# A change to a kernel

A Trainium2 kernel in Tile for eight cores. Each change is traced through the code before it is run; then its result is given, and at the end why.

## The inputs

From the reference program:

~~~python
D_MODEL = 2048
BATCH = 1
SEQ = 256
DEPTH = 2
CHUNK = 64
N_EVEN = (DEPTH + 1) // 2
N_ODD = DEPTH // 2
NORM_EPS = 1e-6
RWKV_WIDTH = D_MODEL // 2
RWKV_HEAD = 64
RWKV_HEADS = RWKV_WIDTH // RWKV_HEAD
DECAY_LORA = max(32, int(round(1.8 * D_MODEL ** 0.5 / 32)) * 32)
AAA_LORA = max(32, int(round(1.8 * D_MODEL ** 0.5 / 32)) * 32)
GATE_LORA = max(32, int(round(0.6 * D_MODEL ** 0.8 / 32)) * 32)
RWKV_LN_EPS = 64e-5
RWKV_PROJ = 3 * RWKV_WIDTH + DECAY_LORA + AAA_LORA + GATE_LORA
SSM_WIDTH = D_MODEL // 2
SSM_HEAD = 64
SSM_HEADS = SSM_WIDTH // SSM_HEAD
SSM_STATE = 128
SSM_GROUPS = 2
SSM_CONV = 4
SSM_CONV_CH = SSM_WIDTH + 2 * SSM_GROUPS * SSM_STATE
SSM_PROJ = SSM_WIDTH + SSM_CONV_CH + SSM_HEADS
IN_AB = RWKV_PROJ + SSM_PROJ
MIX_AB = RWKV_WIDTH + SSM_WIDTH
ATT_HEADS = 16
ATT_HEAD = D_MODEL // ATT_HEADS
LEFT_CHUNKS = 8
BAND = (LEFT_CHUNKS + 1) * CHUNK
REL_PAST_CLIP = 256
REL_FUTURE = CHUNK - 1
REL_BUCKETS = REL_PAST_CLIP + REL_FUTURE + 1
~~~

The reference program's inputs, by name, type and shape, before any split over the cores:

~~~text
x: bfloat16 [1, 256, 2048]
norm_g: bfloat16 [2, 4, 2048]
w_in_ab: bfloat16 [1, 2048, 6096]
rwkv_mu: bfloat16 [1, 3520]
rwkv_w0: bfloat16 [1, 1024]
rwkv_w2: bfloat16 [1, 96, 1024]
rwkv_a0: bfloat16 [1, 1024]
rwkv_a2: bfloat16 [1, 96, 1024]
rwkv_g2: bfloat16 [1, 256, 1024]
rwkv_k_k: bfloat16 [1, 1024]
rwkv_k_a: bfloat16 [1, 1024]
rwkv_r_k: bfloat16 [1, 16, 64]
rwkv_ln_w: bfloat16 [1, 1024]
rwkv_ln_b: bfloat16 [1, 1024]
ssm_conv_w: bfloat16 [1, 4, 1536]
ssm_conv_b: bfloat16 [1, 1536]
ssm_dt_bias: bfloat16 [1, 16]
ssm_A_log: bfloat16 [1, 16]
ssm_D: bfloat16 [1, 16]
ssm_norm_w: bfloat16 [1, 1024]
w_out_ab: bfloat16 [1, 2048, 2048]
w_qkv: bfloat16 [1, 2048, 6144]
attn_rel_bias: bfloat16 [1, 16, 320]
w_out_c: bfloat16 [1, 2048, 2048]
ffn_w_gate: bfloat16 [2, 2048, 5632]
ffn_w_up: bfloat16 [2, 2048, 5632]
ffn_w_down: bfloat16 [2, 5632, 2048]
~~~

## The kernel

This version passes the check below. Parts that the changes do not touch are left out, as marked.

~~~python
import numpy as np
import ml_dtypes
from concourse import mybir, bass
BF = mybir.dt.bfloat16
F32 = mybir.dt.float32
AF = mybir.ActivationFunctionType
OP = mybir.AluOpType
AX = mybir.AxisListType
RANKS = ("core_a", "core_b", "hbm")
EXPC = float(np.exp(-0.5))
def input_shard_spec():
    vec = (None, RANKS)
# ... lines 13 to 22 left out
def _consts():
# ... lines 24 to 28 left out
    same = (p // 64 == f // 64)
# ... lines 30 to 33 left out
    pt, ft = p % 64, f % 64
# ... lines 35 to 55 left out
    f0 = {"mcol": cols}
    f0["gm"] = (p // 64 == np.arange(8)[None, :] // 4)
    return bf0, bf, f0, f32
def _pack(d, dt):
    out, at, n = [], {}, 0
    for k, v in d.items():
        v = np.asarray(v, dtype=np.float32)
        at[k] = (n, v.shape[1])
        n += v.shape[1]
        out.append(v)
    return np.ascontiguousarray(np.concatenate(out, axis=1)).astype(dt), at
def kernel(tc, ins, outs):
    nc = tc.nc
    V, S, G, TE, SP = nc.vector, nc.scalar, nc.gpsimd, nc.tensor, nc.sync
    out = outs[0]
    x = ins["x"]
    pid = nc.partition_id()
    tabs = {}
    for nm, d, dt in zip(("b0", "b1", "f0", "f1"), _consts(), (ml_dtypes.bfloat16, ml_dtypes.bfloat16, np.float32, np.float32)):
        arr, at = _pack(d, dt)
        tabs[nm] = (arr, at, nc.inline_tensor(arr, name="table_" + nm))
    def mm(o, l, r, start=True, stop=True):
        return TE.matmul(o, lhsT=l, rhs=r, start=start, stop=stop)
    def rsq(o, i, eps, scale=1.0):
        S.activation(o, i, AF.Ln, bias=CF("mcol")[:, eps:eps + 1], scale=scale)
        S.activation(o, o, AF.Exp, scale=-0.5)
    def bc(ap, axis, shape):
        return ap.unsqueeze(axis).to_broadcast(shape)
    from contextlib import ExitStack
    es = ExitStack()
    with es:
        wp = es.enter_context(tc.sbuf_pool(name="wp", bufs=1))
# ... lines 88 to 105 stand in the diff
        dnw = wp.tile([128, 6, 2048], BF, name="dn", tag="dn")
        tb = {nm: T([128, tabs[nm][0].shape[1]], BF if nm[0] == "b" else F32, "tb" + nm) for nm in tabs}
        def C(k):
            nm = next(n for n in tabs if k in tabs[n][1])
            a, n = tabs[nm][1][k]
            return tb[nm][:, a:a + n]
# ... lines 112 to 119 left out
        gcol = T([128, 8, 16], F32, "gcol")
# ... lines 121 to 123 left out
        def wload(o, i):
            d = SP.dma_start(out=o, in_=i)
            n = pace[0]
            if len(wdma) >= n:
                tc.add_manual_dep(d.ins, wdma[-n].ins.name,
                                  mybir.DependencyInfo(mybir.DependencyClass.Sync, mybir.DependencyReason.DATA),
                                  reason="pace weight loads")
            wdma.append(d)
        def load_gu(tiles, l, hfs=(0, 1)):
            g = ins["ffn_w_gate"][l].rearrange("(k p) f -> p k f", p=128)
            u = ins["ffn_w_up"][l].rearrange("(k p) f -> p k f", p=128)
            for a, b, pieces in ((0, 256, ((g, 0, 0, 256), (u, 640, 0, 256))),
                                 (256, 512, ((g, 256, 256, 256), (u, 896, 256, 256))),
                                 (512, 704, ((g, 512, 512, 128), (u, 1152, 512, 128), (g, 1280, 640, 64), (u, 1344, 640, 64)))):
                for w, d0, s0, n in pieces:
                    for hf in hfs:
                        wload(tiles[hf][:, :, d0:d0 + n], w[:, hf * 8:hf * 8 + 8, s0:s0 + n])
        def load_dn(tile, l):
            d = ins["ffn_w_down"][l]
            for k in range(5):
                wload(tile[:, k, :], d[k * 128:(k + 1) * 128, :])
            wload(tile[0:64, 5, :], d[640:704, :])
        shared_outs = [t[:] for t in agl + agn + rx + hbuf]
        cc = es.enter_context(tc.collective(replica_groups=[list(range(8))], shared_outs=shared_outs, sems=24))
        sem_at = [0]
        def send(dst, s, **kw):
            sem = cc.sems[sem_at[0]]
            sem_at[0] += 1
# ... lines 152 to 157 stand in the diff
        w2r = stp.tile([128, 2, 128], BF, name="w2r")
        w2p = stp.tile([128, 2, 128], BF, name="w2p")
        g2r = stp.tile([128, 2, 128], BF, name="g2r")
        g2p = stp.tile([128, 2, 128], BF, name="g2p")
        hvec = stp.tile([2, 4], BF, name="hvec")
# ... lines 163 to 166 left out
        rpa = stack.enter_context(tc.sbuf_pool(name="rpa", bufs=1))
        st0 = ExitStack()
        xp = st0.enter_context(tc.sbuf_pool(name="xp", bufs=1))
        win = xp.tile([128, 16, 768], BF, name="win")
        xt = xp.tile([128, 2, 2048], BF, name="xt")
        grow = xp.tile([128, 128], BF, name="grow")
# ... lines 173 to 197 stand in the diff
            G.dma_start(out=prow[row:row + n, j, c0:c0 + w], in_=ap)
        mu = ins["rwkv_mu"]
# ... lines 200 to 211 stand in the diff
        prow_dma(1, 7, ins["ssm_norm_w"][:, :])
# ... lines 213 to 221 stand in the diff
            G.dma_start(out=hvec[:, j:j + 1], in_=ins[n][:, :].rearrange("o h -> h o"))
        wab = ins["w_out_ab"][0]
        for j in range(2):
            wload(wout[:, j, :], wab[bass.ds(pid * 128 + 1024 * j, 128), :])
        load_gu(gu0, 0)
        load_dn(dnw, 0)
        ident = C("ident")
        mc = C("mcol")
        def PC(i):
            return pcol[:, i:i + 1]
        bones, bmean, cent = (stp.tile([128, 128], BF, name=n) for n in ("bones", "bmean", "cent"))
# ... lines 233 to 242 left out
        for t_, val in ((bones, 1.0), (bmean, 1.0 / 64)):
# ... lines 244 to 260 left out
        junk = [hT[:, h * 8:h * 8 + 8, :].rearrange("p b t -> p (b t)") for h in range(2)]
        ps = sm([128, 128], BF)
        TE.transpose(ps[:], grow[:], ident)
        V.tensor_copy(gcol[:].rearrange("p a b -> p (a b)"), ps[:])
        for h in range(2):
            S.activation(junk[h][:, 0:1024], xt[:, h, 0:1024], AF.Square, accum_out=ss[:, 2 * h:2 * h + 1])
            V.tensor_tensor_reduce(out=junk[h][:, 1024:2048], in0=xt[:, h, 1024:2048], in1=xt[:, h, 1024:2048], scale=1.0,
                                   scalar=0.0, op0=OP.mult, op1=OP.add, accum_out=ss[:, 2 * h + 1:2 * h + 2])
            V.tensor_add(rs0[:, h:h + 1], ss[:, 2 * h:2 * h + 1], ss[:, 2 * h + 1:2 * h + 2])
            rsq(rs0[:, h:h + 1], rs0[:, h:h + 1], 6, 1.0 / 2048)
# ... lines 271 to 284 stand in the diff
            if j == 0:
                V.tensor_copy(pcol[:, 16:22], ps[:, 0:6])
                V.tensor_add(pcol[:, 18:19], pcol[:, 18:19], pcol[:, 20:21])
                V.tensor_add(pcol[:, 19:20], pcol[:, 19:20], mc[:, 5:6])
                V.tensor_sub(pcol[:, 19:20], pcol[:, 19:20], pcol[:, 20:21])
            else:
                V.tensor_copy(pcol[:, 0:16], ps[:, 0:16])
                V.tensor_scalar(pcol[:, 22:25], pcol[:, 8:11], -1.0, 1.0, OP.mult, OP.add)
                V.tensor_scalar(pcol[:, 25:26], pcol[:, 3:4], -1.0, 1.0, OP.mult, OP.add)
                V.tensor_scalar(pcol[:, 26:28], pcol[:, 0:2], 40.0, None, OP.add)
        def sigmoid(o, i, bias=None, scale=1.0):
            S.activation(o, i, AF.Relu, bias=mc[:, 10:11] if bias is None else bias, scale=scale)
            S.activation(o, o, AF.Exp, bias=mc[:, 10:11], scale=-1.0)
            S.activation(o, o, AF.Ln, bias=mc[:, 8:9])
# ... lines 299 to 311 stand in the diff
        early = {}
        def R(name, shape=(128, 128), dt=F32):
            late_ = name.rstrip("01") in late_names or name in late_names
            return (rp[0] if late_ else rpa).tile(list(shape), dt, name=name, tag=name)
        rp = [None]
        ex = {n: R("ex_" + n, (128, 2, 2, 64), BF) for n in "abkv"}
        for n in "abkv":
            V.memset(ex[n][:], 0.0)
        def conv(dst, p, h, taps, bias):
            o = h * 128
            if bias is None:
                S.activation(dst[:], p[:, o:o + 128], AF.Copy, scale=taps[-1])
            else:
                S.activation(dst[:], p[:, o:o + 128], AF.Identity, scale=taps[-1], bias=bias)
            for d in range(1, len(taps)):
                s = d if h == 0 else 0
                V.scalar_tensor_tensor(dst[:, s:128], p[:, o + s - d:o + 128 - d], taps[-1 - d], dst[:, s:128], OP.mult, OP.add)
        waits = {}
        mq = {}
        def misc_stage(h):
            q = R(f"mq{h}")
            mq[h] = q
            conv(q, pin["misc"], h, [PC(16), PC(17), PC(18), PC(19)], PC(21))
            e = R("me")
            sigmoid(e[:], q[:], scale=mc[:, 0:1])
            c1, c2 = R("mc1"), R("mc2")
            V.tensor_scalar(c1[:], q[:], mc[:, 2:3], mc[:, 1:2], OP.mult, OP.add)
            V.tensor_scalar(c2[:], q[:], mc[:, 3:4], mc[:, 4:5], OP.mult, OP.add)
# ... lines 340 to 343 left out
        def dt_stage(h):
            ps = sm([128, 128])
# ... lines 346 to 348 left out
            S.activation(ab[:], ab[:], AF.Exp, scale=-1.0)
# ... lines 350 to 354 left out
        def shift1(h, n, i):
            o = R(f"q{n}{h}")
            conv(o, pin[n], h, [PC(8 + i), PC(22 + i)], None)
# ... lines 358 to 366 left out
        ps = sm([128, 2, 128])
        for j in range(2):
            mm(ps[:, j, :], C("perm"), w2r[:, j, :])
        V.tensor_copy(w2p[:], ps[:])
        ps = sm([128, 2, 128])
        pg = C("pg").rearrange("p (a j f) -> p a j f", a=2, j=2)
        for a in range(2):
            for j in range(2):
                mm(ps[:, a, :], pg[:, a, j, :], g2r[:, j, :], j == 0, j == 1)
        S.copy(g2p[:], ps[:])
# ... lines 377 to 380 left out
        def late_setup():
            ps = sm([128, 4])
# ... lines 383 to 386 left out
            V.tensor_scalar(hcol[:, 1:2], hcol[:, 1:2], -1.0, None, OP.mult)
            V.tensor_copy(gmc[:], C("gm")[:, bass.ds(pid, 1)])
            V.tensor_scalar(gsel[:], one[:], gmc[:], 0.25, OP.mult, OP.mult)
            V.tensor_sub(cent[:], ident, bmean[:])
        def res_setup(h):
            ps = sm([128, 16, 16], BF)
            for j in range(16):
                TE.transpose(ps[:, j, :], xo[h][:, j * 128:(j + 1) * 128], ident[0:16, 0:16])
            S.copy(xres[h][:], ps[:])
        def expand(n, h, a, b, op):
            for hd in range(2):
                rows = slice(hd * 64, hd * 64 + 64)
                av = a[rows, :].rearrange("p (c t) -> p c t", c=2)
                bv = b[rows, :].rearrange("p (c t) -> p c t", c=2)
# ... lines 401 to 407 stand in the diff
                q["k"] = shift1(1, "k", 1)
                q["r"] = shift1(1, "r", 0)
            k, r = q["k"], q["r"]
            kx = R("kx")
            V.tensor_scalar(kx[:], k[:], PC(2), None, OP.mult)
            sq = R("ksq", dt=BF)
            S.activation(sq[:], kx[:], AF.Square)
            ps2 = pa_([128, 2, 128])
            mm(ps2[:, 0, :], bones[:], sq[:])
            rn = R("rn")
            V.tensor_scalar(rn[:], ps2[:, 0, :], 1e-24, None, OP.max)
            S.activation(rn[:], rn[:], AF.Ln, scale=float(2 ** 24))
            S.activation(rn[:], rn[:], AF.Exp, scale=-0.5, bias=mc[:, 9:10])
            nk = R("nk")
            V.scalar_tensor_tensor(nk[:], kx[:], -1.0, rn[:], OP.mult, OP.mult)
            yield
            waits["l", h]()
            ps = pa_([128, 4, 128])
# ... lines 426 to 430 left out
            sigmoid(u[:], ps[:, 0, :], bias=PC(26))
            cu = R("cu")
            V.tensor_tensor_scan(cu[:], reset[:], u[:], 0.0, OP.mult, OP.add)
            a = R("a")
            sigmoid(a[:], ps[:, 1, :], bias=PC(27))
            cm = R("cm")
            V.tensor_sub(cm[:], cu[:], u[:])
            e0, e1, e2 = R("e0"), R(f"e1_{h}"), R("e2")
            S.activation(e0[:], cm[:], AF.Exp, scale=-EXPC)
            S.activation(e2[:], cu[:], AF.Exp, scale=EXPC)
            S.activation(e1[:], cu[:], AF.Exp, scale=-EXPC)
            gt = R(f"gt{h}")
            S.copy(gt[:], ps[:, 2, :])
            expand("a", h, nk, e0, OP.mult)
            kb = R("kb")
            V.scalar_tensor_tensor(kb[:], nk[:], -1.0, a[:], OP.mult, OP.mult)
            expand("b", h, kb, e2, OP.mult)
            kf = R("kf")
# ... lines 449 to 454 stand in the diff
            for hd in range(2):
                rows = slice(hd * 64, hd * 64 + 64)
                S.copy(ex["v"][rows, :, hd, :], v[rows, :].rearrange("p (c t) -> p c t", c=2))
            yield
            X = {n: [ex[n][:, c, :, :].rearrange("p h t -> p (h t)") for c in range(2)] for n in "abkv"}
            rc = [rt[:, c * 64:c * 64 + 64] for c in range(2)]
            ps = pa_([128, 2, 2, 128])
            for c in range(2):
                mm(ps[:, 0, c, :], X["b"][c], X["a"][c])
                mm(ps[:, 1, c, :], X["a"][c], X["b"][c])
            Dx, DA = R("Dx", (128, 2, 128), BF), R("DA", (128, 2, 3, 128), BF)
            V.tensor_tensor(Dx[:], ps[:, 0], bc(C("mx"), 1, [128, 2, 128]), OP.mult)
            ma = C("ma").rearrange("p (l f) -> p l f", l=3)
            V.tensor_tensor(DA[:, :, 0, :], ps[:, 1], bc(ma[:, 0, :], 1, [128, 2, 128]), OP.mult)
            yield
            VV = R("VV", (128, 2, 128), BF)
            psv = pa_([128, 2, 128])
            for c in range(2):
                mm(psv[:, c, :], Dx[:, c, :], DA[:, c, 0, :], True, False)
                mm(psv[:, c, :], ident, ident, False, True)
            S.copy(VV[:], psv[:])
            for c in range(2):
                V.tensor_tensor(DA[:, c, 1:3, :], bc(ps[:, 1, c, :], 1, [128, 2, 128]), ma[:, 1:3, :], OP.mult)
            pt = pa_([128, 2, 4, 128], BF)
            for c in range(2):
                for j, n in enumerate("abkv"):
                    TE.transpose(pt[:, c, j, :], X[n][c], ident)
            TK, RH = R("TK", (128, 2, 3, 128), BF), R("RH", (128, 2, 256), BF)
            S.copy(TK[:], pt[:, :, 1:4, :])
            V.tensor_copy(RH[:, :, 0:128], pt[:, :, 0, :])
            yield
            Y1 = R("Y1", (128, 2, 2, 128), BF)
            ps = pa_([128, 2, 2, 128])
            for c in range(2):
                mm(ps[:, 0, c, :], VV[:, c, :], Dx[:, c, :], True, False)
                mm(ps[:, 0, c, :], VV[:, c, :], ident, False, True)
                mm(ps[:, 1, c, :], Dx[:, c, :], VV[:, c, :], True, False)
                mm(ps[:, 1, c, :], ident, VV[:, c, :], False, True)
            V.tensor_copy(Y1[:, 0], ps[:, 0])
            S.copy(Y1[:, 1], ps[:, 1])
            ps = pa_([128, 512])
            pk = ps[:, 0:256].rearrange("p (c f) -> p c f", c=2)
            pr = ps[:, 256:512].rearrange("p (j c f) -> p j c f", j=2, c=2)
            for c in range(2):
                mm(pk[:, c, :], X["k"][c], X["a"][c])
                mm(pr[:, 0, c, :], X["b"][c], rc[c])
                mm(pr[:, 1, c, :], X["k"][c], rc[c])
            AK, AR = R("AK", (128, 2, 128), BF), R("AR", (128, 2, 2, 64), BF)
            V.tensor_tensor(AK[:], pk, bc(C("ms"), 1, [128, 2, 128]), OP.mult)
            V.tensor_tensor(AR[:].rearrange("p j c f -> p (j c) f"), pr.rearrange("p j c f -> p (j c) f"),
                            bc(C("mi"), 1, [128, 4, 64]), OP.mult)
            yield
            def fpair(yT, lvl, name):
                F = R(name, (128, 2, 2, 128), BF)
                p_ = pa_([128, 2, 2, 128])
                for c in range(2):
                    mm(p_[:, 0, c, :], yT[:, c, :], DA[:, c, lvl, :])
                    mm(p_[:, 1, c, :], DA[:, c, lvl, :], yT[:, c, :])
                V.tensor_copy(F[:, 0], p_[:, 0])
                S.copy(F[:, 1], p_[:, 1])
                return F
            F1 = fpair(Y1[:, 0], 1, "F1")
            ps = pa_([128, 2, 128])
            for c in range(2):
                mm(ps[:, c, :], AK[:, c, :], TK[:, c, 2, :])
            S.copy(RH[:, :, 128:256], ps[:])
            yield
            G1 = R("G1", (128, 2, 2, 128), BF)
            ps = pa_([128, 2, 2, 128])
            for c in range(2):
                mm(ps[:, 0, c, :], F1[:, 0, c, :], F1[:, 1, c, :], True, False)
                mm(ps[:, 0, c, :], ident, ident, False, True)
                mm(ps[:, 1, c, :], F1[:, 1, c, :], Y1[:, 1, c, :], True, False)
                mm(ps[:, 1, c, :], ident, Y1[:, 1, c, :], False, True)
            V.tensor_copy(G1[:, 0], ps[:, 0])
            S.copy(G1[:, 1], ps[:, 1])
            yield
            Y2T = R("Y2T", (128, 2, 128), BF)
            ps = pa_([128, 2, 128])
            for c in range(2):
                mm(ps[:, c, :], G1[:, 1, c, :], G1[:, 0, c, :])
            V.tensor_copy(Y2T[:], ps[:])
            yield
            F2 = fpair(Y2T[:], 2, "F2")
            q0 = R("q0", (128, 2, 256), BF)
            ps = pa_([128, 2, 256])
            for c in range(2):
                mm(ps[:, c, :], Y2T[:, c, :], RH[:, c, :])
            V.tensor_copy(q0[:, 0], ps[:, 0])
            S.copy(q0[:, 1], ps[:, 1])
            yield
            FQ = R("FQ", (128, 2, 128), BF)
            ps = pa_([128, 2, 128])
            for c in range(2):
                mm(ps[:, c, :], F2[:, 0, c, :], F2[:, 1, c, :], True, False)
                mm(ps[:, c, :], ident, ident, False, True)
            V.tensor_copy(FQ[:], ps[:])
            q1 = R("q1", (128, 2, 256), BF)
            ps = pa_([128, 2, 256])
            for c in range(2):
                mm(ps[:, c, :], F2[:, 1, c, :], q0[:, c, :], True, False)
                mm(ps[:, c, :], ident, q0[:, c, :], False, True)
            V.tensor_copy(q1[:, 0], ps[:, 0])
            S.copy(q1[:, 1], ps[:, 1])
            yield
            ZU = R("ZU", (128, 2, 256), BF)
            ps = pa_([128, 2, 256])
            for c in range(2):
                mm(ps[:, c, :], FQ[:, c, :], q1[:, c, :])
            V.tensor_copy(ZU[:, 0], ps[:, 0])
            S.copy(ZU[:, 1], ps[:, 1])
            yield
            ps = pa_([128, 4, 128])
            Ry = R("Ry", (128, 2, 64), BF)
            pry = ps[:, 0, :].rearrange("p (c t) -> p c t", c=2)
            for c in range(2):
                mm(pry[:, c, :], ZU[:, c, 0:128], AR[:, 0, c, :])
            V.tensor_tensor(Ry[:], pry, rt[:].rearrange("p (c t) -> p c t", c=2), OP.add)
            GT = R("GT", (128, 2, 128), BF)
            for c in range(2):
# ... lines 575 to 602 stand in the diff
            ysq = R("ysq", dt=BF)
            S.activation(ysq[:], ps[:, 0, :], AF.Square)
            mm(ps[:, 1, :], bmean[:], ysq[:])
            yr = R("yr")
            rsq(yr[:], ps[:, 1, :], 7)
            V.tensor_mul(yr[:], yr[:], ps[:, 0, :])
            V.tensor_scalar(yr[:], yr[:], PC(4), PC(5), OP.mult, OP.add)
            V.tensor_add(yr[:], yr[:], bv[:])
            yab = R(f"yab{h}", dt=BF)
            V.tensor_mul(yab[:], yr[:], gt[:])
            yabs[h] = yab
        yos = {}
        def ssd(h):
            ag = agl[h]
            xs = R("xs")
            conv(xs, pin["xs"], h, [PC(12), PC(13), PC(14), PC(15)], PC(11))
            dt = dt_stage(h)
            e = R("xe")
            sigmoid(e[:], xs[:])
            V.tensor_mul(xs[:], xs[:], e[:])
            yield
            zz = pin["z"][:, h * 128:(h + 1) * 128]
            sz = R("sz")
            sigmoid(sz[:], zz)
            V.tensor_mul(sz[:], sz[:], zz)
            dA = R("dA")
            V.tensor_scalar(dA[:], dt[:], hcol[:, 1:2], None, OP.mult)
            cs = R("cs")
            V.tensor_tensor_scan(cs[:], one[:], dA[:], 0.0, OP.mult, OP.add)
            yield
            ps = sm([128, 4, 128])
            for hd in range(2):
                mm(ps[:, hd, :], selh[:, hd, :], cs[:])
# ... lines 636 to 645 left out
            ps = sm([128, 4, 128])
# ... lines 647 to 651 left out
            V.tensor_tensor(M[:], dl[:], bc(smk[:], 1, [128, 2, 128]), OP.mult)
            xdb = R("xdb", (128, 2, 128), BF)
            V.tensor_mul(xdb[:, 0, :], xs[:], dt[:])
            if h == 0:
                dc = R("dc")
                S.activation(dc[:], cs[:], AF.Exp, scale=-1.0, bias=cs[:, 127:128])
                V.tensor_mul(xdb[:, 1, :], xdb[:, 0, :], dc[:])
            yield
            pt = sm([128, 4, 128], BF)
            TE.transpose(pt[:, 0, :], xdb[:, 0, :], ident)
            if h == 0:
                TE.transpose(pt[:, 1, :], xdb[:, 1, :], ident)
                for a in range(2):
                    TE.transpose(pt[:, 2 + a, :], ag[:, a, :], ident)
                bt = R("bt", (128, 3, 128), BF)
                S.copy(bt[:], pt[:, 1:4, :])
            for hd in range(2):
                S.copy(xdx[:, hd, hd * 64:hd * 64 + 64], pt[:, 0, hd * 64:hd * 64 + 64])
            yield
            ps = sm([128, 4, 128])
            for hd in range(2):
                mm(ps[:, 0, :], xdx[:, hd, :], M[:, hd, :], hd == 0, hd == 1)
            if h == 0:
                for a in range(2):
                    mm(ps[:, 2 + a, :], bt[:, 1 + a, :], bt[:, 0, :])
                S.copy(Hst[:], ps[:, 2:4, :])
            else:
                for a in range(2):
                    mm(ps[:, 1, :], Hst[:, a, :], Cm[:, a, :], a == 0, a == 1)
            y = R("sy")
            V.scalar_tensor_tensor(y[:], xs[:], hcol[:, 2:3], ps[:, 0, :], OP.mult, OP.add)
            if h == 1:
                ecs = R("ecs")
                S.activation(ecs[:], cs[:], AF.Exp)
                V.tensor_mul(ecs[:], ecs[:], ps[:, 1, :])
                V.tensor_add(y[:], y[:], ecs[:])
            V.tensor_mul(y[:], y[:], sz[:])
            sq = R("ssq", dt=BF)
            S.activation(sq[:], y[:], AF.Square)
            yield
            ps = sm([128, 2, 128])
            mm(ps[:, 0, :], oneb[:], sq[:])
            part = R(f"part{h}", (16, 128))
            S.copy(part[:], ps[0:16, 0, :])
            wt = send(agn[h][:], part[:], repeat="R p f -> S (R p) f")
            yield
            wt()
            ps = sm([128, 128])
            mm(ps[:], gsel[:], agn[h][:])
            yr = R("syr")
            rsq(yr[:], ps[:], 6)
            yo = R(f"yob{h}", dt=BF)
            V.scalar_tensor_tensor(yo[:], y[:], PC(7), yr[:], OP.mult, OP.mult)
            yos[h] = yo
        def evac_src(h, j, p):
# ... lines 707 to 710 left out
            else:
                S.copy(o, i)
        def B(name, dt=F32, shape=(128, 16, 16)):
            return (fp if name in ("fe", "fu") else tp).tile(list(shape), dt, name=name, tag=name)
        def stat(v, name):
            sq = B("sq", F32)
            S.activation(sq[:], v, AF.Square)
            r_ = B("r" + name, F32, (128, 16))
            V.tensor_reduce(r_[:], sq[:].rearrange("p b t -> p t b"), AX.X, OP.add)
            return r_
        def stat_mm(r_):
            ps = sm([128, 16])
            mm(ps[:], onem[:], r_[:])
            rsq(r_[:], ps[:], 6)
            return bc(r_[:], 1, [128, 16, 16])
        hcur = {}
        def boundary(i, h, pe_sum):
# ... lines 728 to 748 left out
            if last:
# ... lines 750 to 753 left out
                to = late.tile([16, 2048], BF, name="to", tag="to")
                for half in range(2):
# ... lines 756 to 759 left out
                    if half:
                        S.copy(to[:, 1024:2048], po[:].rearrange("p b f -> p (b f)"))
# ... lines 762 to 767 left out
                SP.dma_start(out=out[0, h * 128:(h + 1) * 128, :], in_=ob)
# ... lines 769 to 771 left out
            xg = B("xg")
            V.tensor_tensor(xg[:], xres[h][:], bc(gcol[:, n1 + 1, :], 2, [128, 16, 16]), OP.mult)
            yield
            rb = stat_mm(r_)
            hb = hbuf[(2 * i + h) % 3]
            ho = B("ho", BF)
            V.tensor_tensor(ho[:], xg[:], rb, OP.mult)
            wt = send(hb[:].rearrange("p r b t -> p r (b t)"), ho[:].rearrange("p b t -> p (b t)"), repeat="R p f -> S p R f")
            hcur[h] = hb
            yield
            wt()
        def hk(hb, k):
            return hb[:, :, k, :]
        def down(h, w, lhs_rhs):
            for j in range(4):
                p = big()
# ... lines 788 to 791 left out
                        mm(p[:, b, :], w[:, wk, o:o + 128], a_, k == 0, k == n - 1)
                evac_src(h, j, p)
                yield
        def ffn(h, gu, dn):
# ... lines 796 to 820 stand in the diff
            i = 0
            for _ in main:
                while side is not None and at and at[0] <= i:
                    next(side, None)
                    at.pop(0)
                i += 1
            if side is not None:
                for _ in side:
                    pass
# ... lines 830 to 833 left out
        next(A)
        next(A)
# ... lines 836 to 839 left out
        rp[0] = stack.enter_context(tc.sbuf_pool(name="rp", bufs=1, reuse_waits="tile"))
        Hst = R("Hst", (128, 2, 128), BF)
        Sst = [R(f"Sst{i}", (128, 128), BF) for i in range(3)]
        xdx = R("xdx", (128, 2, 128), BF)
        V.memset(xdx[:], 0.0)
        SA, Bq, SB = ssd(0), rwkv(1), ssd(1)
        alive = True
        n = 0
# ... lines 848 to 872 stand in the diff
            pass
        for _ in bA:
            pass
        drive(down(1, wout, [(0, yabs[1][:]), (1, yos[1][:])]))
# ... lines 877 to 882 stand in the diff
        qT = late.tile([128, 2, 2, 128], BF, name="qT")
        kT = late.tile([128, 2, 256], BF, name="kT")
        vT = late.tile([128, 2, 2, 128], BF, name="vT")
        vt = late.tile([128, 2, 2, 128], BF, name="vt")
# ... lines 887 to 891 left out
        SP.dma_start(out=rbs[:, 64:384], in_=ins["attn_rel_bias"][0])
        SP.dma_start(out=rbd[:, :], in_=rbs[:])
        for hd in range(2):
            for o in range(2):
                SP.dma_start(out=hk_t[:, hd, o, :],
                             in_=bass.AP(tensor=rbd, offset=hd * 448 + o * 128, ap=[[1, 128], [1, 128]]))
        wqkv = ins["w_qkv"][0].rearrange("(k p) c -> p k c", p=128)
        for j in range(3):
            for k in range(0, 16, 8):
                wload(qkvw[:, k:k + 8, j * 256:(j + 1) * 256], wqkv[:, k:k + 8, bass.ds(pid * 256 + 2048 * j, 256)])
        for j in range(2):
            wload(woc[:, j, :], ins["w_out_c"][0][j * 128:(j + 1) * 128, :])
# ... lines 904 to 906 left out
        next(b)
# ... lines 908 to 910 left out
        dnw1 = wp.tile([128, 6, 2048], BF, name="dn1", tag="dn")
        V.memset(dnw1[64:128, 5, :], 0.0)
        load_dn(dnw1, 1)
        def attention(h):
# ... lines 915 to 928 stand in the diff
                    sl = ps[:, kb * 128:(kb + 1) * 128]
                    mm(sl, hk_t[:, hd, 0 if own else 1, :], C("flip"), True, False)
                    if own:
                        mm(sl, maskL[:], maskR[:], False, False)
                    mm(sl, qT[:, h, hd, :], kT[:, hd, kb * 128:(kb + 1) * 128], False, True)
                nm = B(f"nm{hd}", F32, (128, 2))
                V.reduce_max(nm[:, 0:1], ps[:, 0:nk], AX.X, negate=True)
# ... lines 936 to 966 stand in the diff
            yield
            yield from down(h, woc, [(k, oT[:, h, k, :]) for k in range(2)])
        b = boundary(1, 1, False)
        next(b)
        drive(attention(0), b, [3, 5, 6])
        b = boundary(2, 0, False)
        next(b)
        drive(attention(1), b, [3, 5, 6])
        b = boundary(2, 1, False)
        next(b)
        drive(ffn(0, gu1, dnw1), b, [4, 6, 8])
        b = boundary(3, 0, False)
        next(b)
        drive(ffn(1, gu1, dnw1), b, [4, 6, 8])
        b = boundary(3, 1, True)
        for _ in b:
            pass
~~~

## The check

Each version is built for the chip and then run in the instruction-level simulator with its race detector on. The run must end, and the outputs must be finite and agree with the reference within bounds. A version can fail by a data race, a semaphore race, a deadlock, NaN or inf, wrong values, a read of memory that it has not written, or a refusal by the build. The simulator fills memory that was never written with NaN and refuses most reads of bytes that still belong to an earlier tile. Tile gives a tile its slot at its first write; tiles of one tag take their slots in the order in which the code first writes them, while other ready work may be reordered; a deadlock over slots is found when the kernel is built.

## Change 1, to the kernel above

~~~diff
--- before.py
+++ after.py
@@ -88,18 +88,22 @@
         pp = es.enter_context(tc.sbuf_pool(name="pp", bufs=1))
         tp = es.enter_context(tc.sbuf_pool(name="tp", bufs=1))
         fp = es.enter_context(tc.sbuf_pool(name="fp", bufs=2))
-        psb = es.enter_context(tc.tile_pool(name="psb", bufs=4, space=bass.MemoryType.PSUM))
-        psa = es.enter_context(tc.tile_pool(name="psa", bufs=2, space=bass.MemoryType.PSUM))
-        psc = es.enter_context(tc.tile_pool(name="psc", bufs=2, space=bass.MemoryType.PSUM))
+        psum = {}
+        def psum_pools(owner, **bufs):
+            for n, b in bufs.items():
+                psum[n] = owner.enter_context(tc.tile_pool(name="ps_" + n, bufs=b, space=bass.MemoryType.PSUM,
+                                                           reuse_waits="tile"))
         es.enter_context(tc.manual_schedule())
         def T(shape, dt, name):
             return pp.tile(shape, dt, name=name, tag=name)
         def big(shape=(128, 4, 128), dt=F32):
-            return psb.tile(list(shape), dt, name="big", tag="big")
+            return psum["big"].tile(list(shape), dt, name="big", tag="big")
         def pa(shape, dt=F32):
-            return psa.tile(list(shape), dt, name="pa", tag="pa")
+            return psum["a"].tile(list(shape), dt, name="pa", tag="pa")
+        def pb(shape, dt=F32):
+            return psum["b"].tile(list(shape), dt, name="pb", tag="pb")
         def sm(shape, dt=F32):
-            return psc.tile(list(shape), dt, name="sm", tag="sm")
+            return psum["c"].tile(list(shape), dt, name="sm", tag="sm")
         wout = wp.tile([128, 2, 2048], BF, name="wout")
         gu0 = [wp.tile([128, 8, 1408], BF, name="gu0l"), wp.tile([128, 8, 1408], BF, name="gu0h", tag="guh")]
         woc = wp.tile([128, 2, 2048], BF, name="woc")
@@ -152,6 +156,7 @@
             inc = cc.remote_dma_broadcast_einops(dst, s, remote_sem=sem, **kw)
             return lambda: cc.wait_inc(sem, inc, acquire=[dst])
         stack = ExitStack()
+        psum_pools(stack, big=3, a=2, b=2, c=1)
         stp = stack.enter_context(tc.sbuf_pool(name="stp", bufs=1))
         hT = stp.tile([128, 16, 256], BF, name="hT")
         prow = stp.tile([128, 2, 128], BF, name="prow")
@@ -173,25 +178,29 @@
         xo = [s_[0:16].rearrange("p s b t -> p (s b t)") for s_ in src]
         w_in = ins["w_in_ab"][0].rearrange("(k p) c -> p k c", p=128)
         SP.dma_start(out=xt[:, 0, :], in_=x[0, 0:128, :])
-        S.dma_start(out=tb["b0"][:], in_=tabs["b0"][2][:, :])
-        SP.dma_start(out=xt[:, 1, :], in_=x[0, 128:256, :])
+        S.dma_start(out=xt[:, 1, :], in_=x[0, 128:256, :])
+        SP.dma_start(out=tb["b0"][:], in_=tabs["b0"][2][:, :])
         S.dma_start(out=grow[:], in_=ins["norm_g"][:, :, :].rearrange("l n (b p) -> (l n b) p", p=128))
-        S.dma_start(out=tb["f0"][:], in_=tabs["f0"][2][:, :])
-        S.preload_act_table_set("natural_log_exp_and_others")
+        SP.dma_start(out=tb["f0"][:], in_=tabs["f0"][2][:, :])
         V.memset(win[:, :, 640 + 96:768], 0.0)
         V.memset(prow[:], 0.0)
         V.memset(w2r[:], 0.0)
         for a, b, n in [(0, 5568, 32), (32, 5824, 32), (64, 3264, 32), (96, 3072, 12), (112, 3168, 12), (108, 6080, 2)]:
-            SP.dma_start(out=win[:, :, 640 + a:640 + a + n], in_=w_in[:, :, bass.ds(pid * n + b, n)])
+            wload(win[:, :, 640 + a:640 + a + n], w_in[:, :, bass.ds(pid * n + b, n)])
+        S.dma_start(out=w2r[0:96, 0, :], in_=ins["rwkv_w2"][0])
+        S.dma_start(out=w2r[0:96, 1, :], in_=ins["rwkv_a2"][0])
+        S.dma_start(out=g2r[:], in_=ins["rwkv_g2"][0].rearrange("(j p) c -> p j c", p=128))
+        S.preload_act_table_set("natural_log_exp_and_others")
         blk = {"k": 1024, "r": 0, "v": 2048, "xs": 4544, "z": 3520}
         wcol = {"k": 0, "r": 128, "v": 256, "xs": 384, "z": 512, "misc": 640}
         def win_load(n):
-            SP.dma_start(out=win[:, :, wcol[n]:wcol[n] + 128], in_=w_in[:, :, bass.ds(pid * 128 + blk[n], 128)])
+            for kk in range(0, 16, 8):
+                wload(win[:, kk:kk + 8, wcol[n]:wcol[n] + 128], w_in[:, kk:kk + 8, bass.ds(pid * 128 + blk[n], 128)])
         win_load("k")
-        SP.dma_start(out=tb["f1"][:], in_=tabs["f1"][2][:, :])
         win_load("r")
-        SP.dma_start(out=tb["b1"][:], in_=tabs["b1"][2][:, :])
+        wload(tb["b1"][:], tabs["b1"][2][:, :])
         win_load("v")
+        wload(tb["f1"][:], tabs["f1"][2][:, :])
         win_load("xs")
         win_load("z")
         def prow_dma(j, row, ap, n=1, c0=0, w=128):
@@ -200,12 +209,12 @@
         cw = ins["ssm_conv_w"][0]
         cbias = ins["ssm_conv_b"]
         prow_dma(0, 4, mu[:, bass.ds(pid * 32 + 3264, 32)], 1, 64, 32)
-        prow_dma(0, 4, mu[:, bass.ds(pid * 12 + 3072, 12)], 1, 96, 12)
-        prow_dma(0, 4, mu[:, bass.ds(pid * 12 + 3168, 12)], 1, 112, 12)
-        prow_dma(0, 0, cw[:, bass.ds(pid * 32 + 1024, 32)], 4, 0, 32)
-        prow_dma(0, 0, cw[:, bass.ds(pid * 32 + 1280, 32)], 4, 32, 32)
-        prow_dma(0, 5, cbias[:, bass.ds(pid * 32 + 1024, 32)], 1, 0, 32)
-        prow_dma(0, 5, cbias[:, bass.ds(pid * 32 + 1280, 32)], 1, 32, 32)
+        G.dma_start(out=prow[4:5, 0, 96:128].rearrange("o (j c) -> o j c", j=2)[:, :, 0:12],
+                    in_=mu[:, 3072:3264].rearrange("o (j c) -> o j c", j=2)[:, :, bass.ds(pid * 12, 12)])
+        G.dma_start(out=prow[0:4, 0, 0:64].rearrange("k (j c) -> k j c", j=2),
+                    in_=cw[:, 1024:1536].rearrange("k (j c) -> k j c", j=2)[:, :, bass.ds(pid * 32, 32)])
+        G.dma_start(out=prow[5:6, 0, 0:64].rearrange("k (j c) -> k j c", j=2),
+                    in_=cbias[:, 1024:1536].rearrange("k (j c) -> k j c", j=2)[:, :, bass.ds(pid * 32, 32)])
         for j, n in enumerate(["rwkv_w0", "rwkv_a0", "rwkv_k_k", "rwkv_k_a", "rwkv_ln_w", "rwkv_ln_b"]):
             prow_dma(1, j, ins[n][:, :])
         prow_dma(1, 6, ins["rwkv_r_k"][:, :, :].rearrange("o h c -> o (h c)"))
@@ -213,9 +222,6 @@
         prow_dma(1, 8, mu[0, 0:3072].rearrange("(j c) -> j c", j=3)[:, bass.ds(pid * 128, 128)], 3)
         prow_dma(1, 11, cbias[:, bass.ds(pid * 128, 128)])
         prow_dma(1, 12, cw[:, bass.ds(pid * 128, 128)], 4)
-        S.dma_start(out=w2r[0:96, 0, :], in_=ins["rwkv_w2"][0])
-        S.dma_start(out=w2r[0:96, 1, :], in_=ins["rwkv_a2"][0])
-        S.dma_start(out=g2r[:], in_=ins["rwkv_g2"][0].rearrange("(j p) c -> p j c", p=128))
         for h in range(2):
             G.dma_start(out=xo[h], in_=x[0, bass.ds(pid * 16 + h * 128, 16), :])
         for j, n in enumerate(["ssm_dt_bias", "ssm_A_log", "ssm_D"]):
@@ -271,14 +277,14 @@
             V.tensor_scalar(xt[:, h, :], xt[:, h, :], rs0[:, h:h + 1], None, OP.mult)
         for h in range(2):
             for q in range(2):
-                ps = psb.tile([128, 8, 128], BF, name="xtp", tag="big")
+                ps = big((128, 8, 128), BF)
                 for j in range(8):
                     TE.transpose(ps[:, j, :], xt[:, h, (q * 8 + j) * 128:(q * 8 + j + 1) * 128], ident)
-                if q == 0:
-                    V.tensor_tensor(hT[:, 0:8, h * 128:(h + 1) * 128], ps[:], bc(gcol[:, 0, 0:8], 2, [128, 8, 128]), OP.mult)
-                else:
-                    for j in range(8):
-                        S.activation(hT[:, 8 + j, h * 128:(h + 1) * 128], ps[:, j, :], AF.Copy, scale=gcol[:, 0, 8 + j:9 + j])
+                b0 = q * 8
+                V.tensor_tensor(hT[:, b0:b0 + 5, h * 128:(h + 1) * 128], ps[:, 0:5, :],
+                                bc(gcol[:, 0, b0:b0 + 5], 2, [128, 5, 128]), OP.mult)
+                for j in range(5, 8):
+                    S.activation(hT[:, b0 + j, h * 128:(h + 1) * 128], ps[:, j, :], AF.Copy, scale=gcol[:, 0, b0 + j:b0 + j + 1])
         def prow_cols(j):
             ps = sm([128, 128], BF)
             TE.transpose(ps[:], prow[:, j, :], ident)
@@ -299,13 +305,13 @@
             S.activation(o, o, AF.Exp, scale=-1.0)
         prow_cols(0)
         pin = {}
-        banks = [psb.tile([128, 2, 256], F32, name="pin", tag="big") for _ in range(3)]
+        banks = [big((128, 2, 256)) for _ in range(3)]
         for i_, n in enumerate(["misc", "k", "r", "v", "xs", "z"]):
             pin[n] = banks[i_ // 2][:, i_ % 2, :]
         def inproj(n):
             for k in range(16):
                 mm(pin[n], win[:, k, wcol[n]:wcol[n] + 128], hT[:, k, :], k == 0, k == 15)
-        late_names = {"VV", "Y1", "F1", "G1", "Y2T", "F2", "q0", "FQ", "q1", "ZU", "Ry", "GT", "yb", "bo", "bv", "ysq", "yr",
+        late_names = {"VV", "Y1", "F1", "G1", "Y2T", "F2", "q0", "FQ", "q1", "ZU", "Ry", "GT", "yb", "bv", "ysq", "yr",
                       "xs", "xe", "sz", "dA", "cs", "ccol", "dl", "Cm", "smk", "M", "xd", "xdb", "dc", "bt", "sy",
                       "ecs", "ssq", "part", "syr", "yob", "yab", "Hst", "Sst0", "Sst1", "Sst2", "xdx",
                       "RH", "TK", "AK", "AR"}
@@ -401,7 +407,7 @@
                 V.tensor_tensor(ex[n][rows, :, hd, :], av, bv, op)
         gts, yabs = {}, {}
         def rwkv(h):
-            pa_ = pa if h == 0 else sm
+            pa_ = pa if h == 0 else pb
             ag = agl[h]
             q = qs[h]
             if h == 1:
@@ -449,6 +455,8 @@
             V.tensor_scalar(kf[:], a[:], PC(3), PC(25), OP.mult, OP.add)
             V.tensor_mul(kf[:], kf[:], k[:])
             expand("k", h, kf, e2, OP.mult)
+            bo = R("bo", dt=BF)
+            V.scalar_tensor_tensor(bo[:], r[:], PC(6), kf[:], OP.mult, OP.mult)
             rt = R("rt", dt=BF)
             V.tensor_mul(rt[:], r[:], e1[:])
             v = q["v"]
@@ -575,28 +583,27 @@
                 mm(ps[:, 1 + c, :], ZU[:, c, 0:128], TK[:, c, 0, :], True, False)
                 mm(ps[:, 1 + c, :], ident, ident, False, True)
             S.copy(GT[:], ps[:, 1:3, :])
-            bo = R("bo", dt=BF)
-            V.scalar_tensor_tensor(bo[:], r[:], PC(6), kf[:], OP.mult, OP.mult)
-            yps = pa_([128, 4, 128])
-            yv = yps[:, 0, :].rearrange("p (c t) -> p c t", c=2)
+            mm(ps[:, 3, :], bones[:], bo[:])
+            yps = pa_([128, 128])
+            yv = yps[:].rearrange("p (c t) -> p c t", c=2)
             for c in range(2):
                 ch = h * 2 + c
                 first = ch == 0
                 if ch < 3:
-                    mm(yps[:, 1 + c, :], TK[:, c, 0, :], ZU[:, c, 128:256], True, False)
-                    mm(yps[:, 1 + c, :], TK[:, c, 1, :], TK[:, c, 2, :], False, first)
+                    sps_ = sm([128, 128])
+                    mm(sps_[:], TK[:, c, 0, :], ZU[:, c, 128:256], True, False)
+                    mm(sps_[:], TK[:, c, 1, :], TK[:, c, 2, :], False, first)
                     if not first:
-                        mm(yps[:, 1 + c, :], GT[:, c, :], Sst[ch - 1][:], False, True)
-                    V.tensor_scalar(Sst[ch][:], yps[:, 1 + c, :], e1[:, c * 64 + 63:c * 64 + 64], None, OP.mult)
+                        mm(sps_[:], GT[:, c, :], Sst[ch - 1][:], False, True)
+                    V.tensor_scalar(Sst[ch][:], sps_[:], e1[:, c * 64 + 63:c * 64 + 64], None, OP.mult)
                 mm(yv[:, c, :], ZU[:, c, 128:256], AR[:, 0, c, :], True, False)
                 mm(yv[:, c, :], TK[:, c, 2, :], AR[:, 1, c, :], False, first)
                 if not first:
                     mm(yv[:, c, :], Sst[ch - 1][:], Ry[:, c, :], False, True)
-            mm(ps[:, 3, :], bones[:], bo[:])
             bv = R("bv")
             V.tensor_mul(bv[:], ps[:, 3, :], v[:])
             yb = R("yb", dt=BF)
-            S.copy(yb[:], yps[:, 0, :])
+            S.copy(yb[:], yps[:])
             yield
             ps = pa_([128, 2, 128])
             mm(ps[:, 0, :], cent[:], yb[:])
@@ -796,25 +803,26 @@
             a = act[h]
             hb = hcur[h]
             for gi, blks in enumerate([(0, 1, 5, 6), (2, 3, 7, 8), (4, 10, 9)]):
-                p = big()
+                pg_, pu_ = big((128, 2, 128)), big((128, 2, 128))
                 for j, b in enumerate(blks):
                     c0 = b * 128
+                    o = (pg_ if j < 2 else pu_)[:, j % 2, :]
                     for k in range(16):
-                        mm(p[:, j, :], gu[k // 8][:, k % 8, c0:c0 + 128], hk(hb, k), k == 0, k == 15)
+                        mm(o, gu[k // 8][:, k % 8, c0:c0 + 128], hk(hb, k), k == 0, k == 15)
                     if j == 1:
                         e = B("fe", F32, (128, 2, 128))
                         if gi == 2:
                             ut = B("fu", F32, (64, 128))
-                            S.copy(ut[:], p[64:128, 1, :])
-                        sigmoid(e[:], p[:, 0:2, :])
-                        V.tensor_mul(e[:], e[:], p[:, 0:2, :])
+                            S.copy(ut[:], pg_[64:128, 1, :])
+                        sigmoid(e[:], pg_[:])
+                        V.tensor_mul(e[:], e[:], pg_[:])
                         if gi == 2:
                             V.tensor_tensor(a[0:64, 5, :], e[0:64, 1, :], ut[:], OP.mult)
                     yield
                 if gi < 2:
-                    V.tensor_tensor(a[:, 2 * gi:2 * gi + 2, :], e[:], p[:, 2:4, :], OP.mult)
+                    V.tensor_tensor(a[:, 2 * gi:2 * gi + 2, :], e[:], pu_[:], OP.mult)
                 else:
-                    V.tensor_tensor(a[:, 4, :], e[:, 0, :], p[:, 2, :], OP.mult)
+                    V.tensor_tensor(a[:, 4, :], e[:, 0, :], pu_[:, 0, :], OP.mult)
             yield from down(h, dn, [(k, a[:, k, :]) for k in range(6)])
         def drive(main, side=None, at=()):
             at = list(at)
@@ -848,25 +856,28 @@
         while alive:
             alive = next(A, "end") != "end"
             n += 1
-            if n >= 2:
-                next(SA, None)
+            next(SA, None)
+            if n >= 6:
+                next(Bq)
+        for _ in SA:
+            pass
+        next(SB)
+        next(SB)
         for h in range(2):
             res_setup(h)
-        for _ in SA:
-            pass
         drive(down(0, wout, [(0, yabs[0][:]), (1, yos[0][:])]))
         bA = boundary(0, 0, True)
         next(bA)
-        for _ in range(5):
-            next(Bq)
-            next(SB)
+        next(Bq, None)
+        next(SB)
+        next(Bq, None)
+        next(SB)
         next(bA)
-        next(Bq)
+        next(Bq, None)
         next(bA)
-        next(Bq)
+        next(SB, None)
+        next(Bq, None)
         next(bA)
-        next(SB)
-        next(SB)
         for _ in Bq:
             next(SB, None)
         for _ in SB:
@@ -877,6 +888,7 @@
         bB = boundary(0, 1, True)
         next(bB)
         stack.close()
+        psum_pools(es, big=4, a=2, c=2)
         late = es.enter_context(tc.sbuf_pool(name="late", bufs=1, reuse_waits="tile"))
         qkvw = late.tile([128, 16, 768], BF, name="qkvw")
         gu1l = late.tile([128, 8, 1408], BF, name="gu1l")
@@ -915,14 +927,14 @@
             hb = hcur[h]
             t0 = h * 128
             nk = 128 * (h + 1)
-            p = big()
-            p2 = big()
+            pq = [big((128, 2, 128)) for _ in range(2)]
+            p2 = [big((128, 2, 128)) for _ in range(2)]
             def proj(o, j):
                 for k in range(16):
                     mm(o, qkvw[:, k, j * 128:(j + 1) * 128], hk(hb, k), k == 0, k == 15)
             def scores(hd):
-                S.activation(qT[:, h, hd], p[:, 2 * hd, :], AF.Copy, scale=float(128 ** -0.5))
-                V.tensor_copy(kT[:, hd, t0:t0 + 128], p[:, 2 * hd + 1, :])
+                S.activation(qT[:, h, hd], pq[hd][:, 0, :], AF.Copy, scale=float(128 ** -0.5))
+                V.tensor_copy(kT[:, hd, t0:t0 + 128], pq[hd][:, 1, :])
                 ps = pa([128, 256])
                 for kb in range(h + 1):
                     own = kb == h
@@ -936,31 +948,32 @@
                 pe = B(f"pe{hd}", F32, (128, 256))
                 S.activation(pe[:, 0:nk], ps[:, 0:nk], AF.Exp, bias=nm[:, 0:1], accum_out=nm[:, 1:2])
                 V.reciprocal(nm[:, 1:2], nm[:, 1:2])
-                pb = B(f"pb{hd}", BF, (128, 256))
-                V.tensor_scalar(pb[:, 0:nk], pe[:, 0:nk], nm[:, 1:2], None, OP.mult)
-                return pb
+                pb_ = B(f"pb{hd}", BF, (128, 256))
+                V.tensor_scalar(pb_[:, 0:nk], pe[:, 0:nk], nm[:, 1:2], None, OP.mult)
+                return pb_
             pbs = []
             for hd in range(2):
-                proj(p[:, 2 * hd, :], hd)
+                proj(pq[hd][:, 0, :], hd)
                 yield
-                proj(p[:, 2 * hd + 1, :], 2 + hd)
+                proj(pq[hd][:, 1, :], 2 + hd)
                 pbs.append(scores(hd))
                 yield
             for hd in range(2):
-                proj(p2[:, hd, :], 4 + hd)
-                V.tensor_copy(vT[:, h, hd], p2[:, hd, :])
+                proj(p2[hd][:, 0, :], 4 + hd)
+                V.tensor_copy(vT[:, h, hd], p2[hd][:, 0, :])
                 yield
-            pt = pa([128, 2, 4, 128], BF)
-            for hd in range(2):
-                TE.transpose(pt[:, 1, 2 + hd, :], vT[:, h, hd, :], ident)
-            S.copy(vt[:, h], pt[:, 1, 2:4, :])
+            pt = pa([128, 2, 128], BF)
+            for hd in range(2):
+                TE.transpose(pt[:, hd, :], vT[:, h, hd, :], ident)
+            S.copy(vt[:, h], pt[:])
             pT = B("pT", BF, (128, 2, 2, 128))
             for hd in range(2):
+                pt = sm([128, 2, 128], BF)
                 for kb in range(h + 1):
-                    TE.transpose(pt[:, 0, 2 * hd + kb, :], pbs[hd][:, kb * 128:(kb + 1) * 128], ident)
-                (V.tensor_copy if hd else S.copy)(pT[:, hd, 0:h + 1, :], pt[:, 0, 2 * hd:2 * hd + h + 1, :])
-            ps = pa([128, 2, 128])
-            for hd in range(2):
+                    TE.transpose(pt[:, kb, :], pbs[hd][:, kb * 128:(kb + 1) * 128], ident)
+                (V.tensor_copy if hd else S.copy)(pT[:, hd, 0:h + 1, :], pt[:, 0:h + 1, :])
+            for hd in range(2):
+                ps = pa([128, 2, 128])
                 for kb in range(h + 1):
                     mm(ps[:, hd, :], vt[:, kb, hd, :], pT[:, hd, kb, :], kb == 0, kb == h)
                 (V.tensor_copy if hd else S.copy)(oT[:, h, hd, :], ps[:, hd, :])
~~~

### Trace

1. Hunks in diff order.
 - PSUM pools move into `psum_pools`, with `reuse_waits="tile"` and a new `pb`.
 - The stack phase takes `big=3, a=2, b=2, c=1`.
 - Input DMAs change queue and pacing; win loads are halved over `kk`.
 - prow loads merge pairs of slices, and the w2r/g2r loads move earlier.
 - The transposed-x tiles use `big`, split 5 blocks on V and 3 on S.
 - The pin banks come from `big`, and `bo` leaves `late_names`.
 - `rwkv(1)` uses `pb`. `bo` is computed in the second section, and the states go to `sm` tiles.
 - ffn uses separate gate and up tiles.
 - The driver loop steps `Bq` while `A` is alive and steps `SB` twice before `down`.
 - After `stack.close()` the pools are 4/2/2. Attention splits its PSUM tiles.

2. PSUM space: 3+2+2+1 = 8 banks first, then 4+2+2 = 8. The largest tile, `(128,8,128)` BF, is 8·128·2 = 2048 B, one bank. Both phases fit exactly the 8 banks the Trainium skill's PSUM page gives.

3. Merged prow loads: row 4, columns 96:128 as j=2 by 16, first 12, gives 96:108 and 112:124. The source is 3072+12·pid and 3168+12·pid, since 192/2 = 96. These are the same bytes as before. The cw load has 512/2 = 256, giving 1024+32·pid and 1280+32·pid. Same bytes again; closed.

4. win loads: kk=0 and 8 cover all 16 blocks. `tb["f0"]` is still loaded before `rsq` reads `mcol`, and b1 and f1 are each loaded once. w2r rows are written after `V.memset(w2r[:], 0.0)` in program order. The x transposes write b0..b0+4 on V and b0+5..b0+7 on S, all 8 blocks. Nothing remains unwritten.

5. Do the pin tiles block `down(0, ...)`, now that three pins fill all three `big` slots? misc is read in `misc_stage`. k and r of half 1 are read in the first section of `rwkv(1)`. xs is read in the first section of `ssd(1)` and z in the second. The loop steps `Bq`, and two `next(SB)` calls precede `down`. The v shift of half 1 is in omitted lines, but it must precede `v = q["v"]` in section 2, which the loop also reaches. The question closes on those added calls.

6. Sections of `rwkv`, by yield:
 - 1 nk
 - 2 ex, rt, bo
 - 3 Dx, DA
 - 4 VV, TK, RH
 - 5 AK, AR
 - 6 F1
 - 7 G1
 - 8 Y2T
 - 9 F2, q0
 - 10 q1
 - 11 ZU
 - 12 Ry, GT, states, yb
 - 13 the output

 Two `next(A)` calls are printed before `rp[0]` is set. At most one more can be hidden, because section 4 needs `rp[0]` for `VV`.

7. Loop by hand with two earlier calls. n=1: `A` runs section 3. n=6: `A` section 8, then `Bq` section 1. n=7: `A` section 9, then `Bq` section 2. n=9: `A` 11, `Bq` 4. n=10: `A` 12, `Bq` 5. n=11: `A` ends, `Bq` 6. With one hidden call, `A` is one section further on at every n.

8. Which tiles share one slot across the halves? `R` gives `tag=name`, and rpa has `bufs=1`. `e1_{h}`, `gt{h}` and `yab{h}` carry the half; `rt`, `bo`, `TK` and `DA` do not. At seven sections' lead, a tile written in section i must be last read by section i+7. DA runs 3 to 9 and its limit is 10: fine. AR runs 5 to 12: exactly fine. ex is written at section 2 and read until 5: fine.

9. `rt`: `rt = R("rt", dt=BF)` and `V.tensor_mul(rt[:], r[:], e1[:])` are in section 2. Its last read is `V.tensor_tensor(Ry[:], pry, rt[:]..., OP.add)` in section 12. At n=7 `Bq` writes its own `rt` tile into the only slot, while half 0's is read on V at n=10. The write waits for a release that comes after an instruction behind it on V. A hidden extra `next(A)` puts `A` at section 10 by n=7, still short of 12.

10. `bo`, moved by this change, is the same. `V.scalar_tensor_tensor(bo[:], ...)` in section 2 of `Bq` needs the slot at n=7, and half 0's `mm(ps[:, 3, :], bones[:], bo[:])` is in section 12. That matmul's section needs ZU, whose `V.tensor_copy(ZU[:, 0], ps[:, 0])` is behind the blocked write on V. The move ended the long life of `kf`, yet `bo` now lives across ten sections. TK (4 to 12, rewritten at n=9) is a third case under two early calls.

11. Could reordering free it? `tc.manual_schedule()` is entered, so the written order is the likely queue order; VectorE is strict FIFO by the Trainium skill's PSUM page. Were the scheduler to delay half 1's `bo` and `rt` behind half 0's section 12, the cycle would vanish. The printed lines do not show such a delay.

12. State tiles on `sm` with one slot: each `sps_` is read by `V.tensor_scalar(Sst[ch]...)` before the next one. `SA` is run to its end before the first `next(SB)`, so `ssd(0)` is done with its tiles before `ssd(1)` writes any. `GT` and `Sst[ch - 1]` are written before use. In attention, `pt` of `pa` is copied before later tiles, and gate/up slices map j=0,1 to `pg_` and j=2,3 to `pu_`. These close.

13. Ranking: the slot cycle on `bo` and `rt` arises at n=7 in written order and would be found when the kernel is built, ahead of any run. No value, space or operand fault was found. The forecast is a deadlock, with doubt only about whether scheduling can postpone half 1's writes.

Verdict before the run: it deadlocks (chance of passing: 30 in 100).

### Result

The version deadlocked.

~~~text
concourse.bass_interp.DeadlockException: Deadlock detected!
Tile bo_843 (needed by I-844, InstTensorScalarPtr from kernel.py::459) is waiting for a slot of tag 'bo' (without tag= or offset=, a tile's tag is its name) of pool 'rpa' (bufs=1); all of that tag's slots are held by bo_559.
If the tiles on a line above must be live at the same time, raise bufs= for their tag or give some of them another tag.
Core 0, ins I-846, InstTensorTensor from kernel.py::461 deadlocked waiting for instruction I-844, InstTensorScalarPtr from kernel.py::459 to start in instruction I-846
Core 0, ins I-855, InstTensorCopy from kernel.py::559 deadlocked waiting for instruction I-846, InstTensorTensor from kernel.py::461 to start in instruction I-855
Core 0, ins I-862, InstTensorCopy from kernel.py::565 deadlocked waiting for instruction I-855, InstTensorCopy from kernel.py::559 to start in instruction I-862
Core 0, ins I-863, InstTensorCopy from kernel.py::566 deadlocked waiting for instruction I-862, InstTensorCopy from kernel.py::565 to complete in instruction I-863
Core 0, ins I-868, InstActivation from kernel.py::80 deadlocked waiting for instruction I-863, InstTensorCopy from kernel.py::566 to start in instruction I-868
Core 0, ins I-869, InstActivation from kernel.py::81 deadlocked waiting for instruction I-868, InstActivation from kernel.py::80 to complete in instruction I-869
Core 0, ins I-871, InstTensorScalarPtr from kernel.py::711 deadlocked waiting for instruction I-869, InstActivation from kernel.py::81 to complete in instruction I-871
Core 0, ins I-871, InstTensorScalarPtr from kernel.py::711 deadlocked waiting for instruction I-862, InstTensorCopy from kernel.py::565 to start in instruction I-871
Core 0, ins I-879, InstTensorTensor from kernel.py::474 deadlocked waiting for instruction I-871, InstTensorScalarPtr from kernel.py::711 to start in instruction I-879
Core 0, ins I-880, InstTensorTensor from kernel.py::476 deadlocked wai
~~~

## Trying a fix

Steps 9 and 10 found it: bo_843 (I-844, line 459) awaits bo_559's rpa slot; line 461 queues behind, then 559. Both long-lived tags need a slot per half. TK needs one more section of lead, which starting Bq at n=7 supplies without space.

~~~diff
--- before.py
+++ after.py
@@ -312,5 +312,5 @@
             for k in range(16):
                 mm(pin[n], win[:, k, wcol[n]:wcol[n] + 128], hT[:, k, :], k == 0, k == 15)
-        late_names = {"VV", "Y1", "F1", "G1", "Y2T", "F2", "q0", "FQ", "q1", "ZU", "Ry", "GT", "yb", "bv", "ysq", "yr",
+        late_names = {"VV", "Y1", "F1", "G1", "Y2T", "F2", "q0", "FQ", "q1", "ZU", "Ry", "GT", "yb", "bv", "ysq", "yr", "bo1", "rt1",
                       "xs", "xe", "sz", "dA", "cs", "ccol", "dl", "Cm", "smk", "M", "xd", "xdb", "dc", "bt", "sy",
                       "ecs", "ssq", "part", "syr", "yob", "yab", "Hst", "Sst0", "Sst1", "Sst2", "xdx",
@@ -456,7 +456,7 @@
             V.tensor_mul(kf[:], kf[:], k[:])
             expand("k", h, kf, e2, OP.mult)
-            bo = R("bo", dt=BF)
+            bo = R(f"bo{h}", dt=BF)
             V.scalar_tensor_tensor(bo[:], r[:], PC(6), kf[:], OP.mult, OP.mult)
-            rt = R("rt", dt=BF)
+            rt = R(f"rt{h}", dt=BF)
             V.tensor_mul(rt[:], r[:], e1[:])
             v = q["v"]
@@ -858,5 +858,5 @@
             n += 1
             next(SA, None)
-            if n >= 6:
+            if n >= 7:
                 next(Bq)
         for _ in SA:
~~~

Half 1's bo1 and rt1 get their own slots in rp, 512 B per partition together, and rpa does not grow. Section 4 of Bq now follows section 12 of A, so TK is free; DA, ex and AR have margin. The remaining risks are rp's unprinted space total and a later slot cycle through the single sm bank in left-out lines. Neither shows in the printed code, so a pass is likelier than not. Chance of passing: 77 in 100.

The patched version passed the check.

The run confirms that the four edits together build and pass the check, and that the space in rp suffices; the patched version was not run on a chip. They cure the fault: `bo` and `rt` have a slot per half, and `TK` is free at `Bq` section 4. Given up is one section of overlap: five sections of `Bq` run in the loop, not six. No run tested `rt` or the `TK` threshold alone.

## Why change 1 failed

A tile waits at its first write until a slot of its tag is free, here with the written order kept by `tc.manual_schedule()`; the rule comes from the message and the code. Before the change, `Bq` was first stepped after the loop over `A`, and `bo` was made in section 12, so half 0 had issued its last reads of `bo`, `rt` and `TK` before half 1 wrote any of them.

On a chip. The build stops while the instructions are being ordered, so no program exists and nothing reaches a chip.

The trace in hindsight. The forecast was right. Steps 7, 9 and 10 decided it and hold. The lead of seven is borne out by the wait chain: the copies of `A` section 10 come after the writes of `Bq` section 2 and before the `Dx` product of section 3.

Step 6 left open a hidden `next(A)`, and this order shows that there was none. Step 11 took the queue order from `manual_schedule`; the wait chain confirms it. Step 5's v shift rests on left-out lines.

The patched version names `bo` and `rt` per half and starts `Bq` one pass later for `TK`. That `rt` or `TK` alone would fail was not run.

To carry over. When two generator halves that share one-slot tags are interleaved earlier, or a tile is created in an earlier section, number the sections and compare each shared tile's last-read section with the section that the leading half has issued when the other half first writes that tag.
